# A change to a kernel

A Trainium2 kernel in raw Bass. Each change is traced through the code before it is run; then its result is given, and at the end why.

## The inputs

From the reference program:

~~~python
D_MODEL = 1024
BATCH = 1
SEQ = 2048
DEPTH = 1
CTX_LEN = 256
GRID_W = 64
SSD_HEADS = 8
SSD_HEAD_DIM = 64
SSD_WIDTH = SSD_HEADS * SSD_HEAD_DIM
SSD_GROUPS = 2
SSD_STATE = 64
SSD_CONV = 5
SSD_CHUNK = 128
SSD_XBC = SSD_WIDTH + 2 * SSD_GROUPS * SSD_STATE
DT_MIN = 0.001
DT_MAX = 0.1
GLA_HEADS = 4
GLA_KEY_DIM = 64
GLA_VAL_DIM = 128
GLA_QK = GLA_HEADS * GLA_KEY_DIM
GLA_WIDTH = GLA_HEADS * GLA_VAL_DIM
GLA_GATE_RANK = 16
GLA_GATE_NORM = 16.0
GLA_CHUNK = 64
MIX_WIDTH = SSD_WIDTH + GLA_WIDTH
IN_DIM = SSD_WIDTH + SSD_XBC + SSD_HEADS + 2 * GLA_QK + 2 * GLA_WIDTH + GLA_GATE_RANK
N_EXPERTS = 32
N_EXPERT_GROUPS = 8
EXPERTS_PER_GROUP = N_EXPERTS // N_EXPERT_GROUPS
TOP_K = 2
EXPERT_FF = 512
MOE_BLOCK = 128
NORM_EPS = 1e-6
kernel_name = 'hybrid_ssd_gla_moe_prefix_dit'
~~~

The reference program's inputs, by name, type and shape:

~~~text
x: float32 [1, 2048, 1024]
c: float32 [1, 1024]
ctx: float32 [1, 256, 1024]
c_ctx: float32 [1024]
w_mod: float32 [1, 1024, 6144]
b_mod: float32 [1, 6144]
norm1_g: float32 [1, 1024]
norm2_g: float32 [1, 1024]
w_in: float32 [1, 1024, 2840]
conv_w: float32 [1, 5, 768]
conv_b: float32 [1, 768]
dt_bias_f: float32 [1, 8]
dt_bias_b: float32 [1, 8]
a_log_f: float32 [1, 8]
a_log_b: float32 [1, 8]
d_skip: float32 [1, 8]
ssd_norm_g: float32 [1, 512]
gk_up_f: float32 [1, 16, 256]
gk_bias_f: float32 [1, 256]
gk_up_b: float32 [1, 16, 256]
gk_bias_b: float32 [1, 256]
gla_norm_g: float32 [1, 128]
w_out: float32 [1, 1024, 1024]
w_router: float32 [1024, 32]
router_bias: float32 [32]
w_gate: float32 [1, 32, 1024, 512]
w_up: float32 [1, 32, 1024, 512]
w_down: float32 [1, 32, 512, 1024]
final_norm_g: float32 [1024]
~~~

## The kernel

This version passes the check below. Parts that the changes do not touch are left out, as marked.

~~~python
from contextlib import ExitStack
import concourse.bass as bass
from concourse import mybir
ALU = mybir.AluOpType
ACT = mybir.ActivationFunctionType
F32 = mybir.dt.float32
I32 = mybir.dt.int32
AX = mybir.AxisListType.X
P = 128
D = 1024
KT = D // P
SEQ = 2048
CTX = 256
GRP = 256
# ... lines 15 to 17 left out
LT = SEQ // P
SH, SP_, SN = 8, 64, 64
SW = SH * SP_
# ... lines 21 to 34 left out
NE, NG, EG = 32, 8, 4
# ... lines 36 to 48 left out
T_B, T_K, T_X = 0, 2 * SN, 2 * SN + GQK
T_V = T_X + SW
T_DT = T_V + GW
T_GF = T_DT + 2 * SH
T_LEN = T_GF + 2 * GQK
# ... lines 54 to 74 left out
def build(nc, A, out, debug=()):
# ... lines 76 to 89 left out
    with ExitStack() as top:
        def keep(name, shape, dt=F32):
            return top.enter_context(nc.sbuf_tensor(name, shape, dt))
        C = {n: keep(n, [P, P]) for n in ("ident", "ones", "gt", "lt", "gt_bd", "lt_bd")}
# ... lines 94 to 100 left out
        route = {
# ... lines 102 to 110 left out
        K = {"rec": [recs[:, T_LEN * b:T_LEN * (b + 1)] for b in range(3)], "qk": placed(spans, "right", "qk", 2, [P, 4, 4, P]),
# ... lines 112 to 159 left out
def constants(nc, A, C, slab, rows, loaded, small):
    w_d = A["w_mod"].rearrange("l (k p) (n c) -> l n p k c", p=P, c=MW)[0]
    with ExitStack() as ctx:
        sem = Names(nc, ctx, "cst")
# ... lines 164 to 183 left out
        def _(pool):
            n = 0
            for name in ("ident", "le_bd", "ge_bd", "gt_bd", "lt_bd"):
                pool.memset(C[name][:, :], 1.0 if name != "ident" else 0.0).then_inc(made, 1)
# ... lines 188 to 213 left out
        mm = pe.matmul(acc[32 * j:32 * j + 32, :], cond[:, k, :], slab[:, k - ks[0], :], start=(k < 4), stop=(k >= 4))
# ... lines 215 to 217 left out
        mm = pe.matmul(turn[:, m, :], line[:, m * P:(m + 1) * P], sel[:, :], start=True, stop=True)
    return mm
def modulation(nc, A, C, cond, sel, slab, rows, loaded, small, xg, x_loaded, w_in_sb, w_small, w_in_loaded):
    mod = C["mod"]
    with ExitStack() as ctx:
        sem = Names(nc, ctx, "mod")
# ... lines 224 to 248 left out
        def _(pe):
            pe.wait_ge(small, 16 * 9)
            pe.transpose(rows_t[:, :], rows[:, :], C["ident"][0:N_ROWS, 0:N_ROWS]).then_inc(turned, 1)
# ... lines 252 to 264 left out
            dve.tensor_reduce(sel[:, :], C["ident"][:, :].rearrange("p (j c) -> p c j", j=4)[:, 0:2, :], AX, ALU.add)
# ... lines 266 to 281 left out
def projection(nc, A, C, K, xg, x_loaded, w, w_small, w_loaded, cond, sel, tok_rec, feat_rec, ht_rec):
    mod, ident = C["mod"], C["ident"]
# ... lines 284 to 289 left out
    with ExitStack() as ctx:
        sem = Names(nc, ctx, "prj")
# ... lines 292 to 307 left out
        quarters = sb("quarters", [P, GRP])
# ... lines 309 to 324 left out
        small_ps, small_done, dt_ps, dt_done, g_ps, abs_done, exp_done, ln_done, min_done, g_done = (
            sem(n) for n in ("small_product", "quarters_copied", "dt_product", "dt_copied", "g_product",
# ... lines 327 to 349 left out
        def _(sp):
# ... lines 351 to 355 left out
            for d, n in enumerate(("f", "b")):
                sp.dma_start(K["nega"][:, SH * d:SH * (d + 1)], A[f"a_log_{n}"].to_broadcast([P, SH])).then_inc(a_loaded, 16)
# ... lines 358 to 361 left out
            def load_w(k):
                for n, o in enumerate((O_Z, O_G)):
                    sp.dma_start(w_raw[k % 3][:, n, :], A["w_in"][0][k * P:(k + 1) * P, o:o + SW]).then_inc(K["w_loaded"][k % 3], 16)
            def body(it, use, buf, is_ctx, after):
# ... lines 366 to 375 left out
                if not is_ctx:
                    for s in range(2):
# ... lines 378 to 380 left out
                        sp.dma_start(tok_g[it][:, s, :], tm[buf][s]).then_inc(stored[buf] if after is not None else K["last_stored"], 16)
# ... lines 382 to 384 left out
                if SPLIT <= it < LAT_GROUPS:
                    sp.wait_ge(K["w_lo_done"], it - SPLIT + 1)
# ... lines 387 to 397 left out
        def _(act):
# ... lines 399 to 412 left out
            def body(it, use, buf, is_ctx, after):
                for n in range(5):
                    act.wait_ge(feat_ps, it * 5 + (n + 1))
                    if n < 3:
                        if n == 0 and not is_ctx:
                            act.wait_ge(conv_done, it)
                        act.activation(u_raw[:, 2 * n:2 * n + 2, :], pf[(n) % 2][:, :, :], ACT.Copy).then_inc(u_done, 1)
# ... lines 420 to 429 left out
                for s in range(2):
# ... lines 431 to 433 left out
                    act.activation((tm_ctx if is_ctx else tm[buf])[s][:, T_V:T_V + GW], pz[s][:, :], ACT.Copy).then_inc(tok_done, 1)
                for s in range(2):
# ... lines 436 to 438 left out
                    if s == 0:
                        act.wait_ge(junk_done, it * 4 + (8 if after is not None else 4))
# ... lines 441 to 446 left out
                if it == 1:
                    act.wait_ge(a_loaded, 32)
                    act.activation(K["nega"][:, :], K["nega"][:, :], ACT.Exp).then_inc(a_exp, 1)
# ... lines 450 to 452 left out
                if SPLIT <= it < LAT_GROUPS:
                    k = it - SPLIT
                    act.wait_ge(K["w_loaded"][k % 3], 32 * (k // 3 + 1))
                    act.activation(w_hi[:, k, :, :], w_raw[k % 3][:, :, :], ACT.Copy).then_inc(K["w_hi_done"], 1)
            steps(act, head, body)
        @block.gpsimd
        def _(pool):
# ... lines 460 to 463 left out
            def head(it, use, buf, is_ctx):
# ... lines 465 to 472 left out
                pool.tensor_scalar(rstd[:, :], rstd[:, :], 1.0 / D, EPS, ALU.mult, ALU.add).then_inc(rstd_done, 1)
# ... lines 474 to 480 left out
        def _(pe):
# ... lines 482 to 497 left out
            def body(it, use, buf, is_ctx, after):
# ... lines 499 to 545 left out
                for s in range(2):
                    pe.matmul(pz[s][:, :], quarters[:, s * P:(s + 1) * P], up[:, :], start=True, stop=True).then_inc(g_ps, 1)
                pe.wait_ge(silu_done, it + 1)
                pe.wait_ge(qk_done, it * 2 + 2)
                for s in range(2):
                    for half in range(2):
# ... lines 552 to 559 left out
                        for j, f in enumerate(tiles):
                            mm = pe.transpose(pt[q % 2][:, j * P:(j + 1) * P], fm[:, f, s * P:(s + 1) * P], ident[:, :])
                        mm.then_inc(back_ps, 1)
                if after is not None:
# ... lines 564 to 567 left out
        def _(dve):
            dve.wait_ge(w_loaded, 16 * KT + 16)
            dve.tensor_copy(w_small[:, :, 0:SH], w[:, :, O_DT - O_XBC:O_DT - O_XBC + SH]).then_inc(wsm_done, 1)
            for d in range(2):
                dve.tensor_reduce(sel_dt[:, SH * d:SH * (d + 1)], ident[:, :].rearrange("p (j c) -> p c j", j=4)[:, 0:SH, :], AX,
# ... lines 573 to 590 left out
            def body(it, use, buf, is_ctx, after):
# ... lines 592 to 613 left out
                dve.tensor_scalar(quarters[:, :], psm[:, 0:GRP], ident[:, ONE:ONE + 1], None, ALU.add).then_inc(small_done, 1)
                if after is not None:
                    head(*after)
                if after is not None:
# ... lines 618 to 650 left out
                if after is not None:
# ... lines 652 to 655 left out
                if it == 1:
                    dve.wait_ge(a_exp, 1)
                    dve.tensor_scalar(K["nega"][:, :], K["nega"][:, :], -1.0, None, ALU.mult).then_inc(a_done, 1)
                if SPLIT <= it < LAT_GROUPS:
                    k = it - SPLIT
                    dve.wait_ge(K["w_hi_done"], k + 1)
                    dve.tensor_tensor(w_lo[:, k, :, :], w_raw[k % 3][:, :, :], w_hi[:, k, :, :].bitcast(F32), ALU.subtract).then_inc(K["w_lo_done"], 1)
# ... lines 663 to 670 left out
def chunks(nc, A, C, K, tok_rec, feat_rec, ht_rec, back_state, fwd_chunk, qk_rec, a_rows, zg_rec, w_gated):
# ... lines 672 to 676 left out
    with ExitStack() as ctx:
        sem = Names(nc, ctx, "chk")
# ... lines 679 to 682 left out
        w_his, w_los, w_raw = ([K[n][0], sb(n, [P, KT - KA, 2, SW], F32R)] for n in ("w_hi", "w_lo")), None, K["w_raw"]
        w_his, w_los = w_his
        nega = K["nega"]
        def half(pair, k):
            return pair[0][:, k, :, :] if k < KA else pair[1][:, k - KA, :, :]
        rec, qk, zg, fc, st = (K[n] for n in ("rec", "qk", "zg", "fc", "st"))
        feat = [sb(f"feat{b}", [P, F_TILES, P]) for b in range(NR)]
        ht = [K["hT"][:, :, P:2 * P], K["hT"][:, :, 0:P]]
        x_hi, x_lo = ([sb(f"{n}{b}", [P, KT, P], F32R) for b in range(2)] for n in ("x_hi", "x_lo"))
        ar = [sb(f"ar{b}", [2 * SH, P]) for b in range(2)]
        ex, kend, xw = sb("ex", [P, 2, GQK]), sb("kend", [P, 2, GQK]), sb("xw", [P, 2, SW])
# ... lines 694 to 697 left out
        gate_bc, wo_raw = sb("gate_bc", [P, D]), sb("wo_raw", [P, SW])
# ... lines 699 to 703 left out
        w_loaded, w_hi_done, w_lo_done, last_stored = (K[n] for n in ("w_loaded", "w_hi_done", "w_lo_done", "last_stored"))
        rec_loaded = [sem(f"rec{b}_loaded") for b in range(NR)]
        ht_loaded = [sem(f"ht{b}_loaded") for b in range(2)]
        fc_stored, ar_stored, qk_stored, zg_stored = ([sem(f"{n}{b}_stored") for b in range(2)] for n in ("fc", "ar", "qk", "zg"))
        st_saved = [sem(f"st{b}_saved") for b in range(3)]
# ... lines 709 to 730 left out
        def _(sp):
            def load_w(k):
                for n, o in enumerate((O_Z, O_G)):
                    sp.dma_start(w_raw[k % NW][:, n, :], A["w_in"][0][k * P:(k + 1) * P, o:o + SW]).then_inc(w_loaded[k % NW], 16)
# ... lines 735 to 738 left out
            def load(i):
                if i > CT:
                    sp.dma_start(rec[i % NR][:, :], tok_rec[at(i)]).then_inc(rec_loaded[i % NR], 16)
# ... lines 742 to 747 left out
            for i in range(TILES):
# ... lines 749 to 762 left out
                if CT <= i < LAST:
# ... lines 764 to 767 left out
                    sp.dma_start(back_state[at(i)], st[i % 3][:, :, :].rearrange("p a b -> p (a b)")).then_inc(st_saved[i % 3], 16)
# ... lines 769 to 783 left out
        def _(pool):
            for j in range(2 * KT):
                k, half = j // 2, slice(SW * (j % 2), SW * (j % 2 + 1))
# ... lines 787 to 793 left out
        def _(act):
            def weights(ks):
                for k in ks:
                    act.wait_ge(w_loaded[k % NW], 32 * (k // NW + 1))
                    act.activation(half(w_his, k), w_raw[k % NW][:, :, :], ACT.Copy).then_inc(w_hi_done, 1)
            def features(i):
# ... lines 800 to 803 left out
                act.activation(x_hi[b][:, :, :], ht[b], ACT.Copy).then_inc(x_hi_done, 1)
            def exponentials(i):
# ... lines 806 to 818 left out
                if i >= CT:
                    act.activation(fc[b][:, FC_A:FC_LEN], small[:, 32:48], ACT.Copy).then_inc(small_read, 1)
# ... lines 821 to 830 left out
            def spread_c(i):
# ... lines 832 to 836 left out
                for g in range(2):
                    op = act.activation(cz[64 * g:64 * g + 64, g, :], f[64 * g:64 * g + 64, 1, :], ACT.Copy)
                op.then_inc(cz_done, 1)
            def rows(i):
# ... lines 841 to 844 left out
                act.activation(ar[b][:, :], small[0:2 * SH, 64:192], ACT.Copy).then_inc(ar_done, 1)
            def forward(i):
                b = i % 2
                act.wait_ge(ends_done, 3 * i + 3)
                act.activation(fc[b][:, FC_DEC:FC_DEC + 4], ends[b][:, 16:20], ACT.Copy).then_inc(fwd_done, 1)
                act.wait_ge(grow_done, i + 1 + latents(i + 1))
                act.activation(fc[b][:, FC_DEC + 4:FC_A].rearrange("p (a c) -> p a c", a=2),
                               grow[b][:, 0:2, :].rearrange("p a (c t) -> p a c t", c=2)[:, :, :, 63], ACT.Copy).then_inc(fwd_done, 1)
                act.wait_ge(next_done, i + 1)
                for n, src in enumerate((wide, early, late)):
                    act.activation(fc[b][:, 256 * n:256 * n + 256], src[:, 0:256], ACT.Copy).then_inc(fwd_done, 1)
            def gated(i):
# ... lines 857 to 859 left out
                for n, done in enumerate((z_ps, g_ps)):
                    act.wait_ge(done, latents(i + 1))
# ... lines 862 to 880 left out
        def _(pe):
            def sums(i):
                r = rec[i % NR]
# ... lines 884 to 900 left out
            def gate_product(i, n, done):
# ... lines 902 to 910 left out
                mm.then_inc(done, 1)
            def scores(i):
                pe.wait_ge(small_read, latents(i + 1))
                pe.transpose(small[0:2 * SH, 64:192], fc[i % 2][:, FC_A:FC_LEN], C["ident"][:, :])
                pe.wait_ge(cz_done, latents(i + 1))
                pe.matmul(small[:, 192:448], feat[i % NR][:, 0, :], cz[:, :, :].rearrange("p g i -> p (g i)"), start=True, stop=True).then_inc(scores_ps, 1)
            def products(i):
                r = rec[i % NR]
# ... lines 919 to 934 left out
            for n, to in enumerate((early, late)):
                for j in range(4):
                    mm = pe.matmul(to[:, P * j:P * (j + 1)], C["mod"][:, 2 * KT + 4 * n + j, 0:1].to_broadcast([P, P]), C["ident"][:, :],
# ... lines 938 to 959 left out
        def _(dve):
            dve.memset(st[0][:, :, :], 0.0).then_inc(zeroed, 1)
# ... lines 962 to 971 left out
            def log_decays(i):
# ... lines 973 to 975 left out
                dve.tensor_tensor(dta[i % 2][:, :], rec[i % NR][:, T_DT:T_DT + 2 * SH], nega[:, :], ALU.mult).then_inc(dta_done, 1)
            def weighted(i):
                r = rec[i % NR]
# ... lines 979 to 988 left out
                dve.tensor_tensor(xw[:, :, :].rearrange("p d (h c) -> p d h c", h=SH),
                                  r[:, T_X:T_X + SW].rearrange("p (h c) -> p h c", h=SH).unsqueeze(1).to_broadcast([P, 2, SH, SP_]),
# ... lines 991 to 1006 left out
            def timed_scores(i):
                r, n = rec[i % NR], latents(i)
# ... lines 1009 to 1017 left out
            def states(i):
                now, nxt, e, w = st[i % 3], st[(i + 1) % 3], ends[i % 2], grow[i % 2]
# ... lines 1020 to 1040 left out
            def out_weight(j):
                k, half = j // 2, slice(SW * (j % 2), SW * (j % 2 + 1))
                dve.wait_ge(gate_done, 2)
                dve.wait_ge(wo_loaded, 16 * j + 16)
                gain = C["cols"][:, R_SG + k:R_SG + k + 1] if k < SW // P else C["cols"][:, R_GG:R_GG + 1]
# ... lines 1046 to 1070 left out
def mixer(nc, A, C, K, route, tok_rec, feat_rec, back_state, fwd_chunk, qk_rec, a_rows, zg_rec, w_gated, x_mid, h_rows):
    mod, ident = C["mod"], C["ident"]
# ... lines 1073 to 1076 left out
    with ExitStack() as ctx:
        sem = Names(nc, ctx, "mix")
# ... lines 1079 to 1082 left out
        rec = [K["rec"][b][:, T_X:T_GF] for b in (2, 1)]
        zg, qks, fch = ([K[n][b] for b in (1, 0)] for n in ("zg", "qk", "fc"))
        bst = [K["st"][b] for b in (2, 1)]
        cT = [sb(f"cT{b}", [P, P]) for b in range(2)]
        st = [sb(f"st{b}", [P, 3, 256]) for b in range(2)]
        abc = sb("abc", [P, 2, SH, P])
# ... lines 1089 to 1094 stand in the diff
        junk, xD = K["rec"][0][:, 0:D], K["rec"][0][:, D:D + SW]
        am, both = sb("am", [P, 2, 4, P]), sb("both", [P, 2, 2, P])
        m = sb("m", [P, D])
        m_hi, m_lo = sb("m_hi", [P, KT, P], F32R), sb("m_lo", [P, KT, P], F32R)
        x1 = [sb(f"x1{b}", [P, D]) for b in range(2)]
        xs, xsT = sb("xs", [P, D]), sb("xsT", [P, KT, P])
        ssm, ssx = sb("ssm", [P, 8]), sb("ssx", [P, 1])
        rs, rsx = sb("rs", [P, 8]), sb("rsx", [P, 1])
        py, po, at, tr = ps("py"), ps("po"), ps("at"), ps("tr")
        mhalf, eps_done, eps_added = sb("mhalf", [P, 4]), sem("mhalf_set"), sem("eps_added")
        shift_bc = sb("shift_bc", [P, D])
        w_raw = [x1[0][:, :], x1[1][:, :], xs[:, :], xsT[:, :, :].rearrange("p k c -> p (k c)")]
        NW = len(w_raw)
        ctx_fc = [junk, m]
        front_loaded, rec_loaded, x_loaded, zg_loaded = ([sem(f"{n}{b}_loaded") for b in range(2)] for n in ("front", "rec", "x", "zg"))
# ... lines 1110 to 1119 left out
        y_ps, at_ps, am_done, both_done, o_ps = (
            sem(n) for n in ("y_product", "attn_product", "attn_masked", "attn_summed", "o_product"))
        y_sum, y_gated, y_sq, y_rs, y_done = (sem(n) for n in ("y_sum", "y_gated", "y_square", "y_rstd", "y_normed"))
        o_sq, o_rs, o_normed, o_done = (sem(n) for n in ("o_square", "o_rstd", "o_normed", "o_gated"))
# ... lines 1124 to 1130 stand in the diff
        @block.sync
        def _(sp):
            for t in range(CT):
                sp.dma_start(ctx_fc[t][:, 0:FC_A], fwd_chunk[t][:, 0:FC_A]).then_inc(ctx_loaded, 16)
            sp.dma_start(skip[:, :], A["d_skip"].to_broadcast([P, SH])).then_inc(setup, 16)
            sp.dma_start(w_rt[:, :, :], A["w_router"].rearrange("(k p) e -> p k e", p=P)).then_inc(setup, 16)
# ... lines 1137 to 1144 left out
            def load(t):
# ... lines 1146 to 1154 left out
                sp.dma_start(rec[b], tok_rec[t + CT][:, T_X:T_GF]).then_inc(rec_loaded[b], 16)
# ... lines 1156 to 1187 left out
        def _(pool):
# ... lines 1189 to 1192 left out
            def skipped(t):
# ... lines 1194 to 1197 left out
                pool.tensor_tensor(xD[:, :].rearrange("p (h c) -> p h c", h=SH), rec[t % 2][:, 0:SW].rearrange("p (h c) -> p h c", h=SH),
                                   skip[:, :].unsqueeze(2).to_broadcast([P, SH, SP_]), ALU.mult).then_inc(skip_done, 1)
            eps = [0]
            def rstd(to, of, w, square, done, n):
# ... lines 1202 to 1205 left out
                pool.tensor_tensor(to, to, mhalf[:, 0:w], ALU.pow).then_inc(done, 1)
            skipped(0)
            for n in range(LT + 1):
                now, before, _ = tiles(n)
                if now is not None:
# ... lines 1211 to 1219 left out
                if before is not None:
# ... lines 1221 to 1228 left out
        def _(act):
            def split_m(t, n):
                act.wait_ge(mt_ps, 2 * t + n + 1)
                act.activation(m_hi[:, 4 * n:4 * n + 4, :], tr[:, n, :].rearrange("p (a b) -> p a b", a=4), ACT.Copy).then_inc(hi_done, 1)
            def decays(t, g):
                act.wait_ge(seg_done, 2 * t + g + 1)
                act.activation(E[:, 4 * g:4 * g + 4, :], E[:, 4 * g:4 * g + 4, :], ACT.Exp).then_inc(seg_exp, 1)
            def inter_decays(t):
                act.wait_ge(cs_loaded, 64 * t + 64)
# ... lines 1238 to 1247 stand in the diff
                    act.wait_ge(y_rs, t)
                    act.wait_ge(o_sq, 4 * t)
                if t >= 2:
                    act.wait_ge(x_sq, t - 1)
                act.activation(junk[:, 0:SW], m[:, 0:SW], ACT.Square, scale=SW ** -0.5, accum_out=ssm[:, 4:5]).then_inc(y_sq, 1)
            def normed_y(t):
                act.wait_ge(y_rs, t + 1)
                act.activation(m[:, 0:SW], m[:, 0:SW], ACT.Copy, scale=rs[:, 4:5]).then_inc(y_done, 1)
            def squares_x(t):
# ... lines 1257 to 1261 left out
                act.activation(junk[:, :], x1[t % 2][:, :], ACT.Square, scale=D ** -0.5, accum_out=ssx[:, :]).then_inc(x_sq, 1)
            def squares_o(t):
# ... lines 1264 to 1267 left out
                for h in range(GH):
                    act.activation(junk[:, GV * h:GV * (h + 1)], po[:, h % 2, P * (h // 2):P * (h // 2 + 1)], ACT.Square, scale=GV ** -0.5,
# ... lines 1270 to 1274 left out
            def weights(ks):
                for k in ks:
                    act.wait_ge(w_loaded[k % NW], 16 * (k // NW + 1))
                    act.activation(w_hi[:, k, :], w_raw[k % NW], ACT.Copy).then_inc(w_hi_done, 1)
# ... lines 1279 to 1286 left out
            for n in range(LT + 2):
                now, before, done = tiles(n)
                if before is not None:
# ... lines 1290 to 1293 left out
                if now is not None:
# ... lines 1295 to 1297 left out
                if done is not None:
                    turned_x(done)
                if now is not None:
                    if now + 1 < LT:
# ... lines 1302 to 1307 stand in the diff
        @block.tensor
        def _(pe):
            for n, part in enumerate((4, 3)):
                if n:
                    pe.wait_ge(spread_done, 2 * n)
                for j in range(KT):
                    mm = pe.matmul(tr[:, j // 4, P * (j % 4):P * (j % 4 + 1)], mod[:, part * KT + j, 0:1].to_broadcast([P, P]), ident[:, :],
# ... lines 1315 to 1317 left out
            for k in range(KT):
                mm = pe.matmul(po[:, 0, 0:NE], mod[:, 3 * KT + k, 0:1].to_broadcast([P, P]), w_rt[:, k, :], start=(k == 0), stop=(k == KT - 1))
# ... lines 1320 to 1322 left out
            def turned_m(t, n):
# ... lines 1324 to 1326 left out
                for j in range(4):
                    mm = pe.transpose(tr[:, n, P * j:P * (j + 1)], m[:, P * (4 * n + j):P * (4 * n + j + 1)], ident[:, :])
                mm.then_inc(mt_ps, 1)
            def turned_x(t):
                pe.wait_ge(xs_done, t + 1)
                pe.wait_ge(am_done, min(2 * (t + 2) + 2, 2 * LT))
                for n in range(2):
                    for j in range(4):
                        mm = pe.transpose(at[:, n, P * j:P * (j + 1)], xs[:, P * (4 * n + j):P * (4 * n + j + 1)], ident[:, :])
                    mm.then_inc(xt_ps, 1)
# ... lines 1337 to 1345 left out
                            mm = pe.matmul(tr[:, n, :], a[:, k, :], w[:, k, 512 * n:512 * (n + 1)], start=(k == 0 and i == 0),
                                           stop=(k == KT - 1 and i == 2))
                            if k == KT - 1 and i == 2:
                                mm.then_inc(op_ps, 1)
            def router(t):
                pe.wait_ge(xt_done, 2 * t + 2)
                pe.wait_ge(o_normed, min(t + 3, LT))
# ... lines 1353 to 1360 stand in the diff
                if t >= 2:
                    pe.wait_ge(rec_loaded[t % 2], 32 * (t // 2))
                if t:
                    pe.wait_ge(y_sum, t)
                for h in range(SH):
                    pe.matmul(py[:, h // 4, 64 * (h % 4):64 * (h % 4) + 64], M[:, h, :], rec[t % 2][:, 64 * h:64 * h + 64],
# ... lines 1367 to 1377 left out
            def attn(t):
# ... lines 1379 to 1382 left out
                if t >= 3:
                    pe.wait_ge(xt_done, 2 * (t - 3) + 2)
# ... lines 1385 to 1389 left out
            def gla(t):
                r, qd = rec[t % 2], qks[t % 2][:, 0, :, :]
# ... lines 1392 to 1398 left out
                if t >= 3:
                    pe.wait_ge(log_done, t - 2)
                for pair in range(2):
                    for hh in range(2):
                        h = 2 * pair + hh
                        pe.matmul(po[:, hh, P * pair:P * (pair + 1)], both[:, hh, pair, :], r[:, M_V + GV * h:M_V + GV * (h + 1)],
                                  start=True, stop=False, skip_group_check=True)
                    for d, s_in in enumerate((st[t % 2], bst[t % 2])):
                        for c in range(2):
                            for hh in range(2):
                                mm = pe.matmul(po[64 * c:64 * c + 64, hh, P * pair:P * (pair + 1)],
                                               qd[64 * hh:64 * hh + 64, 2 * d + pair, 64 * c:64 * c + 64],
                                               s_in[64 * hh:64 * hh + 64, 1 + c, P * pair:P * (pair + 1)],
                                               start=False, stop=(d == 1), skip_group_check=True)
                mm.then_inc(o_ps, 1)
            for n in range(LT + 2):
# ... lines 1415 to 1420 stand in the diff
                    turned_m(before, 1)
                if now is not None:
                    gla(now)
                if done is not None:
                    turned_x(done)
                if before is not None:
# ... lines 1427 to 1432 stand in the diff
            for b in range(2):
                dve.memset(st[b][:, :, :], 0.0).then_inc(zeroed, 1)
            dve.wait_ge(zeroed, 2)
            def state_mid(i, t):
                f, now = fch[i % 2] if i >= CT else ctx_fc[i], st[i % 2]
# ... lines 1438 to 1444 left out
            def state_next(i, t):
                f, now, nxt = fch[i % 2] if i >= CT else ctx_fc[i], st[i % 2], st[(i + 1) % 2]
                if t is not None and t:
# ... lines 1448 to 1454 left out
                                             in1=f[:, 512 + P * pair:512 + P * (pair + 1)], op0=ALU.mult, op1=ALU.add)
                dve.wait_ge(decayed, i + 1)
                dve.tensor_tensor(nxt[:, 0, :], nxt[:, 0, :], f[:, 0:256], ALU.add).then_inc(next_done, 1)
            dve.wait_ge(ctx_loaded, 16 * CT)
# ... lines 1459 to 1464 stand in the diff
                    dve.tensor_copy(spread[:, 512 * h:512 * h + 512], tr[:, h, :]).then_inc(spread_done, 1)
            dve.wait_ge(shift_ps, 1)
            dve.tensor_copy(rt_shift[:, :], po[:, 0, 0:NE]).then_inc(shift_done, 1)
            dve.wait_ge(spread_done, 4)
# ... lines 1469 to 1501 left out
            def split_m(t, n):
                dve.wait_ge(hi_done, 2 * t + n + 1)
                dve.tensor_tensor(m_lo[:, 4 * n:4 * n + 4, :], tr[:, n, :].rearrange("p (a b) -> p a b", a=4),
# ... lines 1505 to 1511 stand in the diff
                for hh in range(2):
                    dve.wait_ge(at_ps, t + 1)
                    mask = incl_bd[:, :, :].unsqueeze(2).to_broadcast([P, 2, 2, P])
# ... lines 1515 to 1520 left out
            def gated_y(t):
# ... lines 1522 to 1525 left out
                dve.tensor_tensor(m[:, 0:SW].rearrange("p (g c) -> p g c", g=2), py[:, :, 0:256], xD[:, :].rearrange("p (g c) -> p g c", g=2), ALU.add).then_inc(y_sum, 1)
# ... lines 1527 to 1529 left out
                dve.tensor_tensor(m[:, 0:SW], m[:, 0:SW], zg[t % 2][:, 0, :], ALU.mult).then_inc(y_gated, 1)
# ... lines 1531 to 1536 left out
            def scaled_x(t):
                if t:
                    dve.wait_ge(xt_ps, 2 * t)
# ... lines 1540 to 1543 left out
            def gated_o(t):
# ... lines 1545 to 1547 left out
                dve.tensor_tensor(m[:, SW:D].rearrange("p (a b c) -> p b a c", a=2, b=2), po[:, :, 0:256].rearrange("p b (a c) -> p b a c", a=2),
                                  rs[:, 0:4].rearrange("p (a b) -> p b a", b=2).unsqueeze(3).to_broadcast([P, 2, 2, GV]), ALU.mult).then_inc(o_normed, 1)
                dve.wait_ge(o_normed, t + 1)
                dve.tensor_tensor(m[:, SW:D], m[:, SW:D], zg[t % 2][:, 1, :], ALU.mult).then_inc(o_done, 1)
            segment(0, 0)
            segment(0, 1)
            decayed_scores(0)
            decayed_c(0)
            for n in range(LT + 2):
                now, before, done = tiles(n)
# ... lines 1558 to 1563 stand in the diff
                    weights(range(NW))
                if before is not None:
                    split_m(before, 0)
                    split_m(before, 1)
                if n == 1:
                    weights(range(NW, KT))
                if now is not None:
# ... lines 1571 to 1574 left out
                if now is not None:
                    gated_o(now)
                if more:
                    decayed_scores(now + 1)
                    decayed_c(now + 1)
# ... lines 1580 to 1587 stand in the diff
def load_part(sp, A, weights, w_loaded, n, e, place):
    sp.dma_start(weights[n][:, place, :].rearrange("p a (k f) -> p (a k) f", k=FF // P if n == 2 else KT),
                 A[("w_gate", "w_up", "w_down")[n]][0][e].rearrange("(k p) f -> p k f", p=P)).then_inc(w_loaded[n], 16)
def slots(nc, A, C, route, toks, weights, w_loaded, x_mid, h_rows):
    logits, plan = route["logits"], route["plan"]
    with ExitStack() as ctx:
        sem = Names(nc, ctx, "slt")
# ... lines 1595 to 1598 left out
        s, sel, selm, eq = (sb(n, [P, LT, NE]) for n in ("sig", "sel", "selm", "eq"))
        hot = [sb(f"hot{j}", [P, LT, NE]) for j in range(2)]
        both, base = sb("both", [P, LT, NE]), sb("base", [P, LT, NE])
        bias = sb("bias", [P, NE])
# ... lines 1603 to 1605 left out
        down_g, down_e = sb("down_g", [P, NG]), sb("down_e", [P, NE])
        best = sb("best", [P, LT])
        wsum = sb("wsum", [P, LT])
        prior = sb("prior", [P, LT + 1, NE])
        limits = sb("limits", [P, 16])
        over = sb("over", [P, NE, 16])
        nblk, bend, bstart = sb("nblk", [P, NE]), sb("bend", [P, NE]), sb("bstart", [P, NE])
        diag, ncol, lec = sb("diag", [NE, NE]), sb("ncol", [NE, 1]), sb("lec", [NE, NE])
        past = sb("past", [1, TAB, NE])
# ... lines 1615 to 1625 left out
        spare = sb("spare", [P, D])
        excl, tot, pb = ps("excl", [P, LT, NE]), ps("tot", [P, LT, NE]), ps("pb", [P, 512])
# ... lines 1628 to 1634 left out
        def _(sp):
            sp.dma_start(bias[:, :], A["router_bias"].rearrange("(a e) -> a e", a=1).to_broadcast([P, NE])).then_inc(bias_loaded, 16)
# ... lines 1637 to 1642 left out
        def _(act):
            act.activation(s[:, :, :], logits[:, :, :], ACT.Sigmoid).then_inc(sig_done, 1)
        @block.tensor
        def _(pe):
# ... lines 1647 to 1650 left out
            pe.matmul(pb[:, 0:NE], C["ones"][0:NE, :], lec[:, :], start=True, stop=True).then_inc(bend_ps, 1)
# ... lines 1652 to 1658 left out
        def _(pool):
            pool.iota(down_g[:, :], pattern=[[-1, NG]], base=NG, channel_multiplier=0,
                      allow_small_or_imprecise_dtypes=True).then_inc(made, 1)
            pool.iota(down_e[:, :], pattern=[[-1, NE]], base=NE, channel_multiplier=0,
# ... lines 1663 to 1679 left out
        def _(dve):
            done = [0]
            def then(ins):
                done[0] += 1
                ins.then_inc(chain, 1)
                dve.wait_ge(chain, done[0])
            def over_e(x):
                return x.unsqueeze(2).to_broadcast([P, LT, NE])
# ... lines 1688 to 1690 left out
            then(dve.tensor_tensor(sel[:, :, :], s[:, :, :], bias[:, :].unsqueeze(1).to_broadcast([P, LT, NE]), ALU.add))
# ... lines 1692 to 1700 left out
            then(dve.tensor_reduce(best[:, :], gscore[:, :, :], AX, ALU.max))
# ... lines 1702 to 1704 left out
            then(dve.tensor_reduce(best[:, :], geq[:, :, :], AX, ALU.max))
# ... lines 1706 to 1712 left out
            for j in range(2):
                then(dve.tensor_reduce(best[:, :], selm[:, :, :], AX, ALU.max))
                then(dve.tensor_tensor(eq[:, :, :], selm[:, :, :], over_e(best[:, :]), ALU.is_equal))
                then(dve.tensor_tensor(eq[:, :, :], eq[:, :, :], down_e[:, :].unsqueeze(1).to_broadcast([P, LT, NE]), ALU.mult))
                then(dve.tensor_reduce(best[:, :], eq[:, :, :], AX, ALU.max))
# ... lines 1718 to 1722 left out
            for j in range(2):
                then(dve.tensor_tensor(eq[:, :, :], hot[j][:, :, :], s[:, :, :], ALU.mult))
                then(dve.tensor_reduce(route["gate"][:, :, j], eq[:, :, :], AX, ALU.add))
            then(dve.tensor_tensor(wsum[:, :], route["gate"][:, :, 0], route["gate"][:, :, 1], ALU.add))
            then(dve.reciprocal(wsum[:, :], wsum[:, :]))
            then(dve.tensor_tensor(route["gate"][:, :, :], route["gate"][:, :, :], wsum[:, :].unsqueeze(2).to_broadcast([P, LT, 2]), ALU.mult))
# ... lines 1729 to 1732 left out
            then(dve.tensor_tensor(over[:, :, :], prior[:, LT, :].unsqueeze(2).to_broadcast([P, NE, 16]),
                                   limits[:, :].unsqueeze(1).to_broadcast([P, NE, 16]), ALU.is_gt))
            then(dve.tensor_reduce(nblk[:, :], over[:, :, :], AX, ALU.add))
            then(dve.tensor_scalar(nblk[:, :], nblk[:, :], 1.0, None, ALU.max))
            then(dve.tensor_tensor(diag[:, :], nblk[0:NE, :], C["ident"][0:NE, 0:NE], ALU.mult))
            then(dve.tensor_reduce(ncol[:, :], diag[:, :], AX, ALU.add))
            dve.tensor_scalar(lec[:, :], C["le"][0:NE, 0:NE], ncol[:, :], None, ALU.mult).then_inc(lec_done, 1)
            dve.wait_ge(bend_ps, 1)
            then(dve.tensor_copy(bend[:, :], pb[:, 0:NE]))
# ... lines 1742 to 1744 left out
            then(dve.tensor_tensor(base[:, :, :], base[:, :, :], bstart[:, :].unsqueeze(1).to_broadcast([P, LT, NE]), ALU.add))
            for j in range(2):
                then(dve.tensor_tensor(eq[:, :, :], hot[j][:, :, :], base[:, :, :], ALU.mult))
                then(dve.tensor_reduce(slot_f[:, :, j], eq[:, :, :], AX, ALU.add))
            then(dve.tensor_copy(route["slot"][:, :, :], slot_f[:, :, :]))
            then(dve.tensor_scalar(pos_i[:, :, :], route["slot"][:, :, :], P - 1, None, ALU.bitwise_and))
# ... lines 1751 to 1755 left out
            for c in range(4):
# ... lines 1757 to 1763 left out
                for n, of in enumerate((val, route["gate"])):
                    op = dve.tensor_tensor(parts[b][:, :, n, :], in_block[b][:, :, :], of[:, t, j].unsqueeze(2).to_broadcast([P, H, TAB]), ALU.mult)
                op.then_inc(parts_done, 1)
            def by_block(x):
                return x.unsqueeze(2).to_broadcast([1, TAB, NE])
            def by_expert(x):
                return x.unsqueeze(1).to_broadcast([1, TAB, NE])
            then(dve.tensor_scalar(last[:, :], bend[0:1, NE - 1:NE], -1.0, None, ALU.add))
            then(dve.tensor_tensor(blk[:, :], bnum[0:1, :], last[:, :].to_broadcast([1, TAB]), ALU.min))
            then(dve.tensor_tensor(past[:, :, :], by_block(blk[:, :]), by_expert(bend[0:1, :]), ALU.is_ge))
            then(dve.tensor_reduce(eb[:, :], past[:, :, :], AX, ALU.add))
            then(dve.tensor_copy(plan[:, PL_ORDER:PL_ORDER + TAB], eb[:, :]))
            then(dve.tensor_scalar(plan[:, PL_PAR:PL_PAR + TAB], plan[:, PL_ORDER:PL_ORDER + TAB], 1, None, ALU.bitwise_and))
            then(dve.tensor_scalar(more[:, :], eb[:, :], 1.0, float(NE - 1), ALU.add, ALU.min))
# ... lines 1778 to 1780 left out
            then(dve.tensor_scalar(more[:, :], eb[:, :], float(NE - 1), None, ALU.is_lt))
            then(dve.tensor_tensor(due[:, :], due[:, :], more[:, :], ALU.mult))
            then(dve.tensor_copy(plan[:, PL_LOAD:PL_LOAD + TAB], due[:, :]))
            then(dve.tensor_tensor(npf[:, :], bnum[0:1, 0:MAXB].rearrange("p (a b) -> p a b", b=2)[:, :, 0],
                                   bend[0:1, NE - 1:NE].to_broadcast([1, MAXB // 2]), ALU.is_lt))
            then(dve.tensor_reduce(eb[:, 0:1], npf[:, :], AX, ALU.add))
# ... lines 1787 to 1791 left out
def experts(nc, A, C, route, toks, parts, w_loaded, h_rows, x_mid):
    mod, ident, plan = C["mod"], C["ident"], route["plan"]
# ... lines 1794 to 1797 left out
    with ExitStack() as ctx:
        sem = Names(nc, ctx, "exp")
# ... lines 1800 to 1805 left out
        xg = [sb(f"xg{b}", [P, D]) for b in range(2)]
# ... lines 1807 to 1809 left out
        yb = sb("yb", [P, D])
        to = [sb(f"to{b}", [P, 2], I32) for b in range(2)]
        gate_bc = sb("gate_bc", [P, D])
# ... lines 1813 to 1817 left out
        (pool_held, sync_held, act_held, idx_ready, gate_ps, gate_done, hi_done, lo_done, used, xt_ps,
         xhi_done, xlo_done, silu_done, h_done, ht_ps, hhi_done, hlo_done, y_copied, y_free, y_done, stored) = (
            sem(n) for n in ("pool_held", "sync_held", "act_held", "idx_ready", "gate_spread",
                             "gate_done", "w_hi_done", "w_lo_done", "piece_used", "x_transposed", "x_hi_done", "x_lo_done",
# ... lines 1822 to 1834 left out
        def _(sp):
            sp.wait_ge(gate_done, 2)
            def body(r, u):
                b = r * 2 + u
                with sp.If(entry(sp, b, PL_LOAD, 1) > 0):
                    order, par, e = entry(sp, b, PL_ORDER, NE - 1), entry(sp, b, PL_PAR, 1), entry(sp, b, PL_NEXT, NE - 1)
# ... lines 1841 to 1846 left out
        def _(pool):
# ... lines 1848 to 1855 left out
            for b in range(2, 4):
                pool.wait_ge(xt_ps, 2 * b - 2)
# ... lines 1858 to 1861 left out
            def body(r, u):
                b = r * 2 + u
                hold(pool, xt_ps, b * 2 + 6, pool_held)
# ... lines 1865 to 1879 left out
        def _(act):
            act.wait_ge(gate_done, 2)
            def high(s, part, half, place):
                act.activation(w_hi[:, s % 3:s % 3 + 1, :], raw(part, half, place), ACT.Copy).then_inc(hi_done, 1)
            def features(b, u):
                for q in range(2):
                    act.wait_ge(xt_ps, b * 2 + (q + 1))
                    act.activation(x_hi[u][:, 4 * q:4 * q + 4, :], tx[q][:, :].rearrange("p (a b) -> p a b", a=4),
                                   ACT.Copy).then_inc(xhi_done, 1)
# ... lines 1889 to 1898 left out
            order = entry(act, 1, PL_ORDER, NE - 1)
# ... lines 1900 to 1902 left out
            def body(r, u):
                b = r * 2 + u
                pars = [entry(act, b + n, PL_PAR, 1) for n in range(3)]
                orders = [entry(act, b + n, PL_ORDER, NE - 1) for n in range(3)]
# ... lines 1907 to 1915 left out
                act.activation(h_hi[:, :, :], ph[:, :].rearrange("p (k c) -> p k c", k=KF), ACT.Copy).then_inc(hhi_done, 1)
# ... lines 1917 to 1926 left out
        def _(pe):
            for j in range(KT):
                pe.matmul(pd[j // 4][:, P * (j % 4):P * (j % 4 + 1)], mod[:, 5 * KT + j, 0:1].to_broadcast([P, P]), ident[:, :],
                          start=True, stop=True).then_inc(gate_ps, 1)
            pe.wait_ge(gate_done, 2)
            def turn(b, use, u):
                pe.wait_ge(gathered[u], use * 16 + 16)
                for q in range(2):
                    if type(b) is not int or b:
                        pe.wait_ge(xlo_done, b * 2 + (q - 1))
                    for j in range(4):
                        mm = pe.transpose(tx[q][:, P * j:P * (j + 1)], xg[u][:, P * (4 * q + j):P * (4 * q + j + 1)], ident[:, :])
                    mm.then_inc(xt_ps, 1)
# ... lines 1940 to 1954 left out
            def body(r, u):
# ... lines 1956 to 1962 left out
                for j in range(KF):
                    mm = pe.transpose(ph[:, P * j:P * (j + 1)], h[:, P * j:P * (j + 1)], ident[:, :])
# ... lines 1965 to 1969 left out
                for half in range(2):
                    s = 6 + half
                    pe.wait_ge(lo_done, b * 6 + (s + 1 + CREDIT))
                    for k in range(2):
                        for n in range(2):
                            mm = product(s, b, pd[n], h_hi, h_lo, 2 * half + k, D * k + 512 * n, half + k == 0, half + k == 2)
# ... lines 1976 to 2029 left out
def combine(nc, A, x_mid, out):
# ... lines 2031 to 2033 left out
    with ExitStack() as ctx:
        sem = Names(nc, ctx, "cmb")
        def sb(name, shape, dt=F32):
            return ctx.enter_context(nc.sbuf_tensor(f"{name}_c", shape, dt))
        xr = [sb(f"x{b}", [P, D]) for b in range(LT)]
        o = [sb(f"o{b}", [P, D]) for b in range(NB)]
        junk, fg = sb("junk", [P, D]), sb("fg", [P, D])
# ... lines 2041 to 2048 left out
        def _(sp):
            for t in range(LT):
                sp.dma_start(xr[t][:, :], x_mid_t[t]).then_inc(x_loaded[t], 16)
                if t == 1:
                    sp.dma_start(fg[:, :], A["final_norm_g"].rearrange("(a d) -> a d", a=1).to_broadcast([P, D])).then_inc(fg_loaded, 16)
# ... lines 2054 to 2059 left out
        def _(pool):
            pool.memset(mhalf[:, :], -0.5).then_inc(half_done, 1)
            pool.wait_ge(half_done, 1)
            for t in range(LT):
                pool.wait_ge(ss_done, t + 1)
                pool.tensor_scalar(ss[t][:, :], ss[t][:, :], 1.0 / D, EPS, ALU.mult, ALU.add).then_inc(r_step, 1)
# ... lines 2066 to 2086 left out
_OUTS = [((1, SEQ, D), 'float32')]
# ... lines 2088 to 2103 left out
~~~

## The check

Each version is built for the chip and then run in the instruction-level simulator with its race detector on. The run must end, and the outputs must be finite and agree with the reference within bounds. A version can fail by a data race, a semaphore race, a deadlock, NaN or inf, wrong values, a read of memory that it has not written, or a refusal by the build. The simulator fills memory that was never written with NaN and refuses most reads of bytes that still belong to an earlier tile. The race detector takes semaphore waits and drains, with what follows from them, as order. Queue order serves between TensorE's matmuls and transposes, except in the row-tile case below; on another engine it does not order a compute instruction's write after an earlier compute instruction's read, whatever the distance. It also counts as data races, when nothing orders them, two engines on one PSUM bank and 32-partition quadrant, reads included; two matmuls from different row tiles of one tiling mode into one bank and quadrant; and two Pool instructions in which different Q7 cores both read or both write the same 16 partitions, the cores being counted from each operand's start partition. A wait on an engine's compute instruction covers its earlier compute instructions. Most reads of SBUF or PSUM bytes last written under another tensor's name are refused, padding included.

## Change 1, to the kernel above

~~~diff
--- before.py
+++ after.py
@@ -1089,6 +1089,7 @@
         cs = sb("cs", [P, 2, 4, P])
         w_hi, w_lo = sb("w_hi", [P, KT, D], F32R), sb("w_lo", [P, KT, D], F32R)
         w_rt, rt_shift = sb("w_rt", [P, KT, NE]), sb("rt_shift", [P, NE])
+        sum4, quarters = K["st"][0][:, 0, 0:NE], K["rec"][0][:, D + SW:D + SW + P]
         scale_bc, skip = sb("scale_bc", [P, D]), sb("skip", [P, SH])
         E, other = sb("E", [P, SH, P]), sb("other", [P, 4, P])
         M = sb("M", [P, SH, P])
@@ -1124,7 +1125,9 @@
         mt_ps, hi_done, lo_done, op_ps = (sem(n) for n in ("m_transposed", "m_hi_done", "m_lo_done", "out_product"))
         x_added, x_sq, x_rs, xs_done, rows_added = (
             sem(n) for n in ("x_added", "x_square", "x_rstd", "x_scaled", "rows_added"))
-        xt_ps, xt_done, log_ps, log_done = (sem(n) for n in ("x_transposed", "xT_done", "logits_product", "logits_done"))
+        xt_ps, xt_done, quarter_ps, quarter_done, log_ps, log_done = (
+            sem(n) for n in ("x_transposed", "xT_done", "logit_quarters", "quarters_copied", "logits_product", "logits_done"))
+        sum4_done = sem("sum_4_done")
         block = ctx.enter_context(nc.Block())
         def tiles(n):
             return tuple(t if 0 <= t < LT else None for t in (n, n - 1, n - 2))
@@ -1238,10 +1241,15 @@
                 act.activation(cs[:, :, :, :], cs[:, :, :, :], ACT.Exp).then_inc(cs_exp, 1)
             def turned_x(t):
                 if t:
-                    act.wait_ge(log_ps, t)
+                    act.wait_ge(quarter_ps, t)
                 for n in range(2):
                     act.wait_ge(xt_ps, 2 * t + n + 1)
                     act.activation(xsT[:, 4 * n:4 * n + 4, :], at[:, n, :].rearrange("p (a b) -> p a b", a=4), ACT.Copy).then_inc(xt_done, 1)
+            def quartered(t):
+                act.wait_ge(quarter_ps, t + 1)
+                if t:
+                    act.wait_ge(log_ps, t)
+                act.activation(quarters[:, :], po[:, 0, 256:256 + P], ACT.Copy).then_inc(quarter_done, 1)
             def squares_y(t):
                 act.wait_ge(y_gated, t + 1)
                 if t:
@@ -1302,6 +1310,8 @@
                         decays(now + 1, 0)
                         decays(now + 1, 1)
                         inter_decays(now + 1)
+                if done is not None:
+                    quartered(done)
                 if before is not None:
                     squares_x(before)
                     act.dma_start(x_mid_t[before], x1[before % 2][:, :]).then_inc(x1_stored[before % 2], 16)
@@ -1353,8 +1363,13 @@
                 if t:
                     pe.wait_ge(log_done, t)
                 for k in range(KT):
-                    mm = pe.matmul(po[:, 0, 256:256 + NE], xsT[:, k, :], w_rt[:, k, :], start=(k == 0), stop=(k == KT - 1))
-                mm.then_inc(log_ps, 1)
+                    j = k % 4
+                    mm = pe.matmul(po[32 * j:32 * j + 32, 0, 256:256 + P], w_rt[:, k, :], xsT[:, k, :], start=(k < 4), stop=(k >= 4))
+                mm.then_inc(quarter_ps, 1)
+            def logit_sums(t):
+                pe.wait_ge(quarter_done, t + 1)
+                pe.wait_ge(sum4_done, 1)
+                pe.matmul(po[:, 0, 256 + P:256 + P + NE], quarters[:, :], sum4[:, :], start=True, stop=True).then_inc(log_ps, 1)
             def ssd(t):
                 h_f, h_b = st[t % 2], bst[t % 2]
                 pe.wait_ge(m_ready, 2 * t + 2)
@@ -1415,6 +1430,9 @@
                 now, before, done = tiles(n)
                 if now is not None:
                     attn(now)
+                if n >= 3:
+                    logit_sums(n - 3)
+                if now is not None:
                     ssd(now)
                 if before is not None:
                     turned_m(before, 0)
@@ -1427,6 +1445,7 @@
                     project(before, range(KT))
                 if done is not None:
                     router(done)
+            logit_sums(LT - 1)
         @block.vector
         def _(dve):
             incl_bd = C["incl_bd"]
@@ -1459,6 +1478,7 @@
             for i in range(CT):
                 state_mid(i, None)
                 state_next(i, None)
+            dve.tensor_reduce(sum4[:, :], ident[:, :].rearrange("p (j c) -> p c j", j=4), AX, ALU.add).then_inc(sum4_done, 1)
             for n, spread in enumerate((scale_bc, shift_bc)):
                 dve.wait_ge(spread_ps, n + 1)
                 for h in range(2):
@@ -1505,7 +1525,7 @@
                                   m_hi[:, 4 * n:4 * n + 4, :].bitcast(F32), ALU.subtract).then_inc(lo_done, 1)
             def logits(t):
                 dve.wait_ge(log_ps, t + 1)
-                dve.tensor_tensor(route["logits"][:, t, :], po[:, 0, 256:256 + NE], rt_shift[:, :], ALU.add).then_inc(log_done, 1)
+                dve.tensor_tensor(route["logits"][:, t, :], po[:, 0, 256 + P:256 + P + NE], rt_shift[:, :], ALU.add).then_inc(log_done, 1)
             def masked_attn(t):
                 if t:
                     dve.wait_ge(both_done, t)
@@ -1558,6 +1578,9 @@
                 more = now is not None and now + 1 < LT
                 if now is not None:
                     masked_attn(now)
+                if n >= 3:
+                    logits(n - 3)
+                if now is not None:
                     state_mid(now + CT, now)
                     state_next(now + CT, now)
                 if n == 0:
@@ -1580,8 +1603,7 @@
                 if before is not None:
                     residual(before)
                     scaled_x(before)
-                if done is not None:
-                    logits(done)
+            logits(LT - 1)
 TAB = MAXB + 4
 PL_ORDER, PL_PAR, PL_NEXT, PL_LOAD, PL_PAIRS = 0, TAB, 2 * TAB, 3 * TAB, 4 * TAB
 PL_LEN = PL_PAIRS + 1
~~~

### Trace

**Step 1. The hunks.**
- Views: `sum4` = `K["st"][0][:, 0, 0:NE]`, `quarters` = `K["rec"][0][:, D + SW:D + SW + P]`.
- Semaphores: `quarter_ps`, `quarter_done`, `sum4_done` are new.
- ScalarE: `turned_x` waits on `quarter_ps`. The new `quartered(t)` copies `po[:, 0, 256:384]` into `quarters`, and its call precedes `squares_x`.
- TensorE: `router` writes four 32-partition slices of `po` bank 0, columns 256:384. The new `logit_sums` writes columns 384:416; it is called for n-3 after `attn(now)` and once after the loop.
- VectorE: one reduce makes `sum4`. `logits` reads 384:416 and moves to n-3 after `masked_attn`, with a final call for LT-1.

**Step 2. Do the views overlap live bytes?** T_X = 128+256 = 384, T_V = 896, T_DT = 1408, T_GF = 1424, T_LEN = 1936. `quarters` is columns 1536:1664 of slot 0, inside 1936. `junk` holds 0:1024 and `xD` 1024:1536. `ctx_fc[0]` lies in `junk`. The mixer's `rec` uses slots 2 and 1. `bst` is `K["st"][b] for b in (2, 1)`, so `st[0]` is not loaded here, and the mixer's `st` is a separate `sb`. Both views keep their parent's name and are written in this phase before being read. The waits that end the chunk phase's DMA out of `st[0]` (last i = 15) are in lines left out.

**Step 3. Is the algebra right?** For router k, j = k % 4. The stationary `w_rt[:, k, :]` is [128, 32] and the moving `xsT[:, k, :]` is [128, 128], so the output is [32 experts, 128 tokens], which matches `po[32*j:32*j+32, 0, 256:384]`. Quarter j sums k = j and j+4. `sum4[p, c]` sums ident[p, 32j+c] over j, which is 1 where p % 32 == c; the shape is [128, 32]. Then `quarters.T @ sum4` gives [token, expert], the sum of the four quarters. The 128-float width ends at 384 and the result at 416, inside the 512-float bank. The operands are fp32 in SBUF with PSUM output, and the ScalarE copy reads PSUM, which is legal.

**Step 4. Do the start flags destroy a partial sum?** The Trainium skill's PSUM page says a first matmul clears bits over the bank times the quadrants it writes. Starts are k = 0..3, each in its own quadrant, and k = 4..7 add there. Each has all 128 rows, so these are column tiles of one row group. `logit_sums` starts with all four quadrants and clears the bits of bank 0. Its place is after `attn` and before `gla(now)`, whose group opens later; the previous `router` group closed and was read. Nothing is open then.

**Step 5. Bank 0 of `po`, pair by pair, at middle trip n = 5.**
- PE `router(3)` waits `o_normed` >= 6, so `gated_o(5)` has read and, before it, the squares it scales by. It also waits `log_done` >= 3, so `logits(2)` has read.
- ACT `quartered(3)` waits `quarter_ps` >= 4. The next PE write to this bank is `logit_sums(3)` at n = 6, which waits `quarter_done` >= 4. `attn(6)` between them uses `at`.
- DVE `logits(3)` at n = 6 waits `log_ps` >= 4. TensorE meanwhile goes on to `ssd(6)` on `py` and `turned_m` on `tr`, then `gla(6)`, which writes bank 0.

Can `gla(6)` collide with that read? It carries `pe.wait_ge(log_done, t - 2)`, i.e. >= 4, and `logits(3)` makes exactly 4. The bound fits the moved call. `squares_o(6)` follows the `gla` product, so it also follows `logits(3)`.

**Step 6. First trips.** n = 2: `router(0)` has no `log_done` wait; it waits `o_normed` >= 3. `quartered(0)` waits `quarter_ps` >= 1. n = 3: `logit_sums(0)` waits `quarter_done` >= 1 and `sum4_done` >= 1; `gla(3)` waits `log_done` >= 1, met by `logits(0)` at the same n. `sum4` is written in VectorE's setup and `sum4_done` covers it for TensorE.

**Step 7. Reuse of `quarters` and `xsT`.** `quartered(t)` overwrites `quarters` after `act.wait_ge(log_ps, t)`, so `logit_sums(t-1)` has read. `turned_x(t)` overwrites `xsT` after `quarter_ps` >= t; the only steady reader of `xsT` is now `router(t-1)`, whose last matmul increments it. That wait covers the earlier matmuls on the queue.

**Step 8. Is there a cycle?** At n = 5, ACT stops in `quartered(3)` before `squares_x(4)`. It needs `router(3)`, which needs `gated_o(5)`, `log_done` 3 and `xt_done` 8. `turned_x(3)` on ACT is earlier, and `logits(2)` and `gated_o(5)` come before `scaled_x(4)` on VectorE, which is where `squares_x(4)` matters. VectorE's `decayed_scores(6)` and `decayed_c(6)` can need `decays(6)` and `inter_decays(6)`; both precede `quartered(3)` on ACT. `project(4)` comes before `router(3)` on PE and its split halves precede `gated_o` on VectorE. `logits(2)` at n = 5 needs `logit_sums(2)`, after only `attn(5)` on PE, and `quartered(2)` from ACT's n = 4 trip. VectorE's `masked_attn(5)` before it needs `attn(5)`, which is ahead of `logit_sums`. No cycle shows.

**Step 9. Last trips.** LT = 16, n runs to 17. n = 16: `logits(13)` makes 14, and `router(14)` waits `log_done` >= 14 and `o_normed` >= 16. n = 17: `logit_sums(14)`, `logits(14)` makes 15, and `router(15)` waits 15; `quartered(15)` waits `quarter_ps` >= 16 and `log_ps` >= 15. After the loops, `logit_sums(15)` and `logits(15)` close. All sixteen tiles are written once.

**Step 10. Did the removed late `logits` carry order for others?** `scaled_x` keeps its own `dve.wait_ge(xt_ps, 2 * t)`. `turned_x` on PE keeps `am_done` against `at`, and `attn` keeps its `xt_done` wait. Any waits of the sync and Pool queues on `log_done` would be in lines left out of the print; none is printed. Three semaphores are few, though the phase's total cannot be formed.

**Step 11. Weighing.** No fault follows from the printed lines. The riskiest new access is VectorE's read of `po` bank 0 in `logits(n-3)` beside TensorE's coming `gla(n)`, closed by `pe.wait_ge(log_done, t - 2)`. What remains open is unseen use of `K["st"][0]` and its final store. The forecast is a pass.

Verdict before the run: it passes the check (chance of passing: 86 in 100).

### Result

The version passed the check. It also gave the right result on a Trainium2 chip.

## Why change 1 passed

A near version failed with a data race:

~~~text
PsumBankConflict: PSUM bank conflict (core 0): PE WRITE(po_m) and the earlier DVE READ(po_m) both use PSUM bank 2, partitions 0-31, and nothing orders them: the earlier instruction is DVE instruction #1358 and engine PE is only synchronized with DVE instructions through #1357.
Prior Instruction I-11665 : DVE TensorTensor wait:S[mix_logits_product]>=15 out=[dt.float32@logits_set+448:[[512, 128], [1, 32]]] in=[dt.float32@po_m_set+384:[[1024, 128], [1, 32]], dt.float32@rt_shift_m_set:[[32, 128], [1, 32]]] op=AluOpType.add  update:S[mix_logits_done]++1
[cut]
~~~

From that version to this one:

~~~diff
--- before.py
+++ after.py
@@ -1361,4 +1361,6 @@
                 pe.wait_ge(xt_done, 2 * t + 2)
                 pe.wait_ge(o_normed, min(t + 3, LT))
+                if t:
+                    pe.wait_ge(log_done, t)
                 for k in range(KT):
                     j = k % 4
~~~

In the new version the logits path has three engines on `po` bank 0: `router` writes columns 256 to 383, `quartered` reads them, and `logit_sums` writes 384 to 415, which `logits` reads. `router(t)` must not write before `logits(t-1)` has read. Columns do not matter: the PSUM page forbids two engines on one bank and quadrant at once.

The line that holds this is `pe.wait_ge(log_done, t)` in `router`. The near version lacks it. Its message names the VectorE read with `mix_logits_product` >= 15, output at `logits_set+448` = 14*32 and input at `po_m_set+384`, so `logits(14)`. The PE write to partitions 0-31 is most likely the j = 0 matmul of `router(15)`.

The other wait there, `pe.wait_ge(o_normed, min(t + 3, LT))`, asks for min(18, 16) = 16. `gated_o(15)` gives that at n = 15, but `logits(14)` runs at n = 17. In middle trips `gated_o(t+2)` follows `logits(t-1)` on VectorE, so `o_normed` covers the read; at the tail it saturates. With the wait, `router(15)` needs `log_done` 15, which `logits(14)` makes.

The trace in hindsight. The forecast was right. Step 9 decided it: `router(15)` "waits 15", and `logits(14)` "makes 15", exactly the pair in the near version's message. Step 5 closed the middle trips with `log_done` >= 3 and the `gla(6)` bound of 4. Step 11 ranked `logits` beside `gla` as riskiest; the near run puts the thin spot at `router` on the last trip. Step 2 left the chunk phase's store out of `K["st"][0]` open, and step 10 any unseen waits on `log_done`; the simulator pass settles both for the simulator. Step 8's claims about what `scaled_x`, `project` and the decay calls wait for rest partly on left-out lines.

To carry over. When a PSUM read is moved to a later loop trip, check every later TensorE write to that bank and quadrant on the last trips too, where a wait capped with `min(..., LT)` no longer covers the moved read.
